# A change to a kernel

A Trainium2 kernel in raw Bass. Each change is traced through the code before it is run; then its result is given, and at the end why.

## The inputs

From the reference program:

~~~python
D_MODEL = 1024
BATCH = 1
SEQ = 1024
DEPTH = 1
N_MIXERS = 2
N_ATTN_LAYERS = (DEPTH + N_MIXERS - 1) // N_MIXERS
N_SSM_LAYERS = DEPTH // N_MIXERS
ATTN_HEAD_DIM = 64
ATTN_HEADS = D_MODEL // ATTN_HEAD_DIM
Q_BLOCK = 128
SSM_EXPAND = 2
SSM_D_INNER = SSM_EXPAND * D_MODEL
SSM_HEAD_DIM = 64
SSM_HEADS = SSM_D_INNER // SSM_HEAD_DIM
SSM_GROUPS = 8
SSM_STATE = 128
SSM_CONV = 4
SSM_CHUNK = 128
SSM_XBC = SSM_D_INNER + 2 * SSM_GROUPS * SSM_STATE
FFN_DIM = 2816
FFN_CONV = 3
PLE_DIM = 256
LN_EPS = 1e-5
RMS_EPS = 1e-5
DEEPNORM_ALPHA = (2 * DEPTH) ** 0.25
DEEPNORM_BETA = (8 * DEPTH) ** -0.25
RET_HEADS = 4
RET_HEAD_DIM = D_MODEL // 2 // RET_HEADS
RET_WIDTH = RET_HEADS * RET_HEAD_DIM
RET_CHUNK = 128
DN_HEADS = 4
DN_HEAD_DIM = D_MODEL // 2 // DN_HEADS
DN_WIDTH = DN_HEADS * DN_HEAD_DIM
DN_CHUNK = 64
CONV_WIDTH = 4
ROPE_THETA = 10000.0
N_GROUPS = 4
EXPERTS_PER_GROUP = 8
N_EXPERTS = N_GROUPS * EXPERTS_PER_GROUP
TOP_K = 2
D_EXPERT = D_MODEL // 2
N_MOD = 6
def setup_inputs(seed=0):
    out = dict(first_inputs(seed))
    for name, value in second_inputs(seed + 1).items():
        if name != "x":
            out[name + "_2"] = value
    return out
def setup_inputs(seed=0):
    import zlib
    import numpy as np
    out = dict(_drawn_inputs(seed))
    spreads = {}
    factors = {'ffn_conv_b': 3.982,
     'ple_b_gate': 8.0,
     'norm1_w_2': 3.395,
     'dn_norm_w_2': 6.807,
     'norm2_w_2': 2.821,
     'b_group_2': 8.701,
     'b_expert_2': 8.0,
     'final_norm_w_2': 26.423}
    for name, (base, spread) in spreads.items():
        noise = np.random.default_rng([zlib.crc32(name.encode()), seed]).standard_normal(out[name].shape)
        drawn = base * np.exp(spread * noise) if base else spread * noise
        out[name] = __import__('jax').numpy.asarray(drawn.astype(out[name].dtype))
    for name, factor in factors.items():
        out[name] = (out[name] * factor).astype(out[name].dtype)
    return out
~~~

## The kernel

This version passes the check below. Parts that the changes do not touch are left out, as marked.

~~~python
from contextlib import ExitStack
import numpy as np
import concourse.bass as bass
from concourse import mybir
F32 = mybir.dt.float32
F32R = mybir.dt.float32r
BF16 = mybir.dt.bfloat16
I32 = mybir.dt.int32
U32 = mybir.dt.uint32
ALU = mybir.AluOpType
ACT = mybir.ActivationFunctionType
AX_X = mybir.AxisListType.X
ds = bass.ds
P = 128
T = 1024
D = 1024
TT = T // P
DT = D // P
HALF = 512
NH = D // HALF
HEADS = 16
HD = 64
# ... lines 23 to 28 left out
EPS = 1e-6
MH = 4
MHD = 128
# ... lines 32 to 37 left out
TOP = 2
# ... lines 39 to 66 left out
def stage_values(nc, d, m):
    with ExitStack() as ctx:
        def sb(name, shape, dt=F32):
            return ctx.enter_context(nc.sbuf_tensor(name, shape, dt))
        def sem(name):
            return nc.alloc_semaphore(name)
# ... lines 73 to 90 left out
        ps = m.ps
# ... lines 92 to 189 left out
def stage_attention(nc, d, m):
    with ExitStack() as ctx:
        def sb(name, shape, dt=F32):
            return ctx.enter_context(nc.sbuf_tensor(name, shape, dt))
        def sem(name):
            return nc.alloc_semaphore(name)
# ... lines 196 to 202 left out
        inv = sb("inv", [P, 4])
# ... lines 204 to 208 left out
        turned, turned_out, inverted, o_out = (sem("p_turned"), sem("p_turned_out"), sem("inverted"),
                                               sem("o_out"))
        ps = m.ps
# ... lines 212 to 229 left out
        def _(pe):
            with pe.Fori(0, PAIRS // 2) as i:
                for s in range(2):
# ... lines 233 to 270 left out
                    def weigh(u):
                        head, t = u // TT, u % TT
                        pe.wait_ge(turned_out, base + u + 1)
                        pe.wait_ge(o_out, base + max(u - 1, 0))
                        group(pe, ps[:, 6 + u % 2, 0:HD],
                              [(probsT[:, u % 2, k, :], vp[:, s, k, head * HD:(head + 1) * HD])
                               for k in range(t + 1)]).then_inc(weighed[s], 1)
# ... lines 278 to 318 left out
        def _(act):
            with act.Fori(0, PAIRS // 2) as i:
                for s in range(2):
                    base = UNITS * (2 * i + s)
                    for n in range(4):
                        act.wait_ge(proj_bank, 4 * (2 * i + s) + n + 1)
                        j, h = n // 2, n % 2
                        act.activation(qk[:, s, j, h * HALF:(h + 1) * HALF], ps[:, n, :], ACT.Copy,
                                       scale=(HD ** -0.5 if j == 0 else 1.0)).then_inc(proj_out, 1)
                    for u in range(UNITS):
                        act.wait_ge(maxed, base + u + 1)
                        act.wait_ge(turned, base + max(u - 1, 0))
                        act.activation(probs[:, u % 2, 0:(u % TT + 1) * P],
                                       scores_at(u)[:, 0:(u % TT + 1) * P], ACT.Exp,
                                       bias=top[:, u % 4:u % 4 + 1],
                                       accum_out=total[:, u % 4:u % 4 + 1]).then_inc(exped, 1)
# ... lines 335 to 345 left out
        self.std = sb(name + "_std", [P, TT, 2])
# ... lines 347 to 349 left out
        self.var_done, self.rooted = sem(name + "_var_done"), sem(name + "_rooted")
        self.inverted, self.normed = sem(name + "_inverted"), sem(name + "_normed")
# ... lines 352 to 374 left out
def stage_attention_out(nc, d, m):
    with ExitStack() as ctx:
        def sb(name, shape, dt=F32):
            return ctx.enter_context(nc.sbuf_tensor(name, shape, dt))
        def sem(name):
            return nc.alloc_semaphore(name)
# ... lines 381 to 383 left out
        loaded, x_loaded = sem("ao_loaded"), sem("ao_x_loaded")
        turned, turned_out = sem("o_turned"), sem("oT_out")
        mixed, added = sem("ao_mixed"), sem("ao_added")
        x_turned, high_done, low_done = sem("ao_x_turned"), sem("x1_high_done"), sem("x1_low_done")
        spilled = sem("ao_x1_spilled")
        ps = m.ps
# ... lines 390 to 402 left out
        def _(pe):
# ... lines 404 to 409 left out
            for t in range(TT + 2):
# ... lines 411 to 417 left out
                if t >= 2:
# ... lines 419 to 421 left out
                    turn_tile(pe, ps, 4 + 2 * (t % 2), m.res[:, t - 2, :], m.ident[:]).then_inc(x_turned, 1)
        @block.vector
        def _(dve):
# ... lines 425 to 433 left out
            for t in range(TT):
                for n in range(NH):
                    half = m.res[:, t, n * HALF:(n + 1) * HALF]
                    dve.wait_ge(mixed, 2 * t + n + 1)
                    dve.scalar_tensor_tensor(half, half, ALPHA, ps[:, 2 * (t % 2) + n, :], ALU.mult,
                                             ALU.add).then_inc(added, 1)
                dve.wait_ge(added, 2 * t + 2)
# ... lines 441 to 446 left out
        def _(act):
            for t in range(TT + 2):
                if t < TT:
                    norm.on_scalar(act, t)
                if t >= 2:
                    act.wait_ge(x_turned, t - 1)
                    act.activation(m.x_high[:, :, (t - 2) * P:(t - 1) * P], two_banks(ps, 4 + 2 * (t % 2)),
                                   ACT.Copy).then_inc(high_done, 1)
# ... lines 455 to 459 left out
def stage_ffn_up(nc, d, m):
    with ExitStack() as ctx:
        def sb(name, shape, dt=F32):
            return ctx.enter_context(nc.sbuf_tensor(name, shape, dt))
        def sem(name):
            return nc.alloc_semaphore(name)
        TAPS = 3
# ... lines 467 to 471 left out
        gate = sb("ffn_gate", [P, 2, T])
        taps_loaded = sem("taps_loaded")
        loaded = sem("up_loaded")
# ... lines 475 to 477 left out
        gated = [sem("up_gated0"), sem("up_gated1")]
        ps = m.ps
# ... lines 480 to 506 left out
        def _(pe):
            with pe.Fori(0, FT // 2) as i:
                for s in range(2):
                    pe.wait_ge(gated[s], i)
# ... lines 511 to 519 left out
        def _(act):
            act.wait_ge(taps_loaded, 32)
            with act.Fori(0, FT // 2) as i:
                for s in range(2):
# ... lines 524 to 526 left out
                    act.activation(conv[:, s, :], g_of(s), ACT.Identity, bias=bias[:, ds(c, 1)],
                                   scale=taps[:, ds(c, 1), TAPS - 1]).then_inc(tap2, 1)
                    act.wait_ge(tap0, c + 1)
                    act.wait_ge(gated[s], i)
                    act.activation(gate[:, s, :], conv[:, s, :], ACT.Gelu).then_inc(gelued, 1)
        @block.vector
        def _(dve):
            dve.wait_ge(taps_loaded, 32)
            with dve.Fori(0, FT // 2) as i:
                for s in range(2):
# ... lines 537 to 545 left out
                    dve.tensor_tensor(m.hT[:, ds(c, 1), :].rearrange("p c t -> p (c t)"), gate[:, s, :], u_of(s),
                                      ALU.mult).then_inc(gated[s], 1)
def stage_ffn_down(nc, d, m):
    with ExitStack() as ctx:
        def sb(name, shape, dt=F32):
            return ctx.enter_context(nc.sbuf_tensor(name, shape, dt))
        def sem(name):
            return nc.alloc_semaphore(name)
# ... lines 554 to 559 left out
        loaded, w_high_done, w_split, h_high_done, h_split, multiplied = (two("down_" + n) for n in (
            "loaded", "w_high_done", "w_split", "h_high_done", "h_split", "multiplied"))
        g_loaded, summed, added = sem("ln2_loaded"), sem("down_summed"), sem("down_added")
        x_turned, x_turned_out = sem("x2_turned"), sem("x2_turned_out")
        x1_loaded = sem("down_x1_loaded")
        ps = m.ps
# ... lines 566 to 582 left out
        def _(sp):
# ... lines 584 to 588 left out
            sp.dma_start(m.res[:], d["x1_rows"]).then_inc(x1_loaded, 16)
# ... lines 590 to 594 left out
        def _(act):
            def high(half, s, k, before, first, last):
                if not (isinstance(before, int) and before == 0):
                    act.wait_ge(multiplied[s], before)
                act.activation(h_high[:, s], m.hT[:, at(k), half * HALF:(half + 1) * HALF]
                               .rearrange("p a t -> p (a t)"), ACT.Copy).then_inc(h_high_done[s], 1)
                act.wait_ge(loaded[s], 16 * before + 16)
                act.activation(w_high[:, s], w[:, s], ACT.Copy).then_inc(w_high_done[s], 1)
# ... lines 603 to 606 left out
            for t in range(TT):
                act.wait_ge(x_turned, t + 1)
                act.activation(m.xT[:, :, t * P:(t + 1) * P], two_banks(ps, 2 * (t % 2)),
                               ACT.Copy).then_inc(x_turned_out, 1)
# ... lines 611 to 622 left out
        def _(pe):
            def multiply(half, s, k, before, first, last):
                pe.wait_ge(h_split[s], before + 1)
                pe.wait_ge(w_split[s], before + 1)
                for t in range(BACK):
                    for n in range(NH):
                        if first and half:
                            pe.wait_ge(added, NH * t + n + 1)
                        c, cols = slice(t * P, (t + 1) * P), slice(n * HALF, (n + 1) * HALF)
# ... lines 632 to 639 left out
            for t in range(TT):
# ... lines 641 to 643 left out
                turn_tile(pe, ps, 2 * (t % 2), m.res[:, t, :], m.ident[:]).then_inc(x_turned, 1)
        @block.vector
        def _(dve):
# ... lines 647 to 651 left out
            for half in over_features(dve, low):
                if half == 0:
                    dve.wait_ge(x1_loaded, 16)
                for t in range(BACK):
                    for n in range(NH):
                        row = m.res[:, half * BACK + t, n * HALF:(n + 1) * HALF]
# ... lines 658 to 661 left out
                        dve.scalar_tensor_tensor(row, row, ALPHA, ps[:, NH * t + n, :], ALU.mult, ALU.add
                                                 ).then_inc(added, 1)
            dve.wait_ge(added, NH * TT)
            dve.wait_ge(g_loaded, 32)
            for t in range(TT):
                norm.on_vector(dve, m.res[:, t, :], t)
def stage_per_layer_input(nc, d, m):
    with ExitStack() as ctx:
        def sb(name, shape, dt=F32):
            return ctx.enter_context(nc.sbuf_tensor(name, shape, dt))
        def sem(name):
            return nc.alloc_semaphore(name)
# ... lines 674 to 680 left out
        loaded, p_loaded, c_loaded = sem("ple_loaded"), sem("ple_p_loaded"), sem("c_loaded")
        a_loaded = [sem(f"ada_loaded{n}") for n in range(N_MOD)]
        ada = [sem(f"ada_step{n}") for n in range(N_MOD)]
        summed, biased, gated, scaled, added = (sem("ple_summed"), sem("ple_biased"), sem("ple_gated"),
                                                sem("ple_scaled"), sem("ple_added"))
        c_silu = sem("c_silu")
        ps = m.ps
# ... lines 688 to 703 left out
        def _(pe):
            pe.wait_ge(p_loaded, 48)
            pe.wait_ge(loaded, 16 * NH)
            for t in range(TT):
                rows = slice(t * P, (t + 1) * P)
                for n in range(NH):
                    i = NH * t + n
                    b = 2 * (i % 4)
                    cols = slice(n * HALF, (n + 1) * HALF)
# ... lines 713 to 715 left out
                    group(pe, ps[:, b + 1, :], [(pT[:, k, rows], wp[:, k, cols]) for k in range(PLE // P)]
                          ).then_inc(summed, 1)
        @block.scalar
        def _(act):
            act.wait_ge(c_loaded, 16)
            act.activation(c[:], c[:], ACT.Silu).then_inc(c_silu, 1)
            for i in range(NH * TT):
                act.wait_ge(biased, i + 1)
                act.activation(z[:, i % 2], z[:, i % 2], ACT.Sigmoid).then_inc(gated, 1)
        @block.vector
        def _(dve):
            dve.wait_ge(p_loaded, 48)
            dve.wait_ge(c_silu, 1)
            def ada_product(j):
                k, n = j // N_MOD, j % N_MOD
                acc = m.mod[:, n * D:(n + 1) * D]
# ... lines 732 to 738 left out
            for i in range(NH * TT):
                t, n = i // NH, i % NH
                b = 2 * (i % 4)
                cols = slice(n * HALF, (n + 1) * HALF)
                dve.wait_ge(summed, i + 1)
                if i >= 2:
                    dve.wait_ge(added, i - 1)
                dve.tensor_tensor(z[:, i % 2], ps[:, b, :], bg[:, cols], ALU.add).then_inc(biased, 1)
                for j in range(PER_HALF * i, PER_HALF * (i + 1)):
                    ada_product(j)
                dve.wait_ge(gated, i + 1)
                dve.tensor_tensor(z[:, i % 2], z[:, i % 2], ps[:, b + 1, :], ALU.mult).then_inc(scaled, 1)
                dve.wait_ge(scaled, i + 1)
                dve.tensor_tensor(m.res[:, t, cols], m.res[:, t, cols], z[:, i % 2], ALU.add
                                  ).then_inc(added, 1)
def stage_modulation(nc, d, m):
    with ExitStack() as ctx:
        b = ctx.enter_context(nc.sbuf_tensor("b_ada", [P, N_MOD * D], F32))
        nw = ctx.enter_context(nc.sbuf_tensor("norm_w", [P, 2, D], F32))
        loaded, summed, added = (nc.alloc_semaphore(n)
# ... lines 759 to 767 left out
        def _(pe):
            for j in range(CH):
                if j >= 8:
                    pe.wait_ge(added, j - 7)
                pe.matmul(m.ps[:, j % 8, :], m.ones[:], m.mod[:, j * HALF:(j + 1) * HALF],
                          start=True, stop=True).then_inc(summed, 1)
        @block.vector
        def _(dve):
            dve.wait_ge(loaded, 48)
            for j in range(CH):
                cols = slice(j * HALF, (j + 1) * HALF)
                dve.wait_ge(summed, j + 1)
                dve.tensor_tensor(m.mod[:, cols], m.ps[:, j % 8, :], b[:, cols], ALU.add).then_inc(added, 1)
            dve.wait_ge(added, CH)
            for j in range(2):
                scale = m.mod[:, (3 * j + 1) * D:(3 * j + 2) * D]
                dve.scalar_tensor_tensor(scale, scale, 1.0, nw[:, j, :], ALU.add, ALU.mult)
def stage_modulated_norm(nc, d, m, name, second):
    with ExitStack() as ctx:
        def sb(name, shape, dt=F32):
            return ctx.enter_context(nc.sbuf_tensor(name, shape, dt))
        def sem(name):
            return nc.alloc_semaphore(name)
        square = sb(name + "_square", [P, D])
        ss = sb(name + "_ss", [P, TT])
        inv = sb(name + "_inv", [P, TT])
        h = sb(name + "_h", [P, 2, D])
        squared, meaned, rooted, inverted, scaled, shifted = (
            sem(name + "_" + n) for n in ("squared", "meaned", "rooted", "inverted", "scaled", "shifted"))
# ... lines 797 to 799 left out
        shift, scale = m.mod[:, j * D:(j + 1) * D], m.mod[:, (j + 1) * D:(j + 2) * D]
        block = ctx.enter_context(nc.Block())
        @block.scalar
        def _(act):
            for t in range(TT):
                if t:
                    act.wait_ge(squared, t)
                act.activation(square[:], m.res[:, t, :], ACT.Square, accum_out=ss[:, t:t + 1]
                               ).then_inc(squared, 1)
            act.wait_ge(meaned, 1)
            act.activation(ss[:], ss[:], ACT.Sqrt).then_inc(rooted, 1)
            for t in range(TT):
                act.wait_ge(turned, t + 1)
                act.activation(m.xT[:, :, t * P:(t + 1) * P], two_banks(m.ps, 2 * (t % 2)), ACT.Copy
                               ).then_inc(turned_out, 1)
        @block.vector
        def _(dve):
            dve.wait_ge(squared, TT)
            dve.tensor_scalar(ss[:], ss[:], 1.0 / D, EPS, ALU.mult, ALU.add).then_inc(meaned, 1)
            dve.wait_ge(rooted, 1)
            dve.reciprocal(inv[:], ss[:]).then_inc(inverted, 1)
            dve.wait_ge(inverted, 1)
            for t in range(TT):
# ... lines 823 to 827 left out
                dve.scalar_tensor_tensor(h[:, s], m.res[:, t, :], inv[:, t:t + 1], scale, ALU.mult, ALU.mult
# ... lines 829 to 847 left out
def stage_project_rows(nc, d, m):
    with ExitStack() as ctx:
        def sb(name, shape, dt=F32):
            return ctx.enter_context(nc.sbuf_tensor(name, shape, dt))
        def sem(name):
            return nc.alloc_semaphore(name)
        w = sb("w_rows", [P, 2, DT, HALF])
        wab = sb("w_ab", [P, DT, 2 * MH])
        loaded = [sem("rows_loaded0"), sem("rows_loaded1")]
        ab_loaded, summed, out, ab_summed = sem("ab_loaded"), sem("rows_summed"), sem("rows_out"), sem("ab_summed")
        ps = m.ps
# ... lines 859 to 882 left out
        def _(act):
            for n in range(ROW_CHUNKS):
                for t in range(TT):
# ... lines 886 to 889 left out
                    else:
                        act.activation(m.r_qkv[:, n - 2, t, :], ps[:, t, :], ACT.Copy).then_inc(out, 1)
            act.wait_ge(ab_summed, 1)
            act.activation(m.ab[:].rearrange("p t c -> p (t c)"), ps[:, 0, 0:TT * 2 * MH], ACT.Copy)
def stage_project_cols(nc, d, m):
    with ExitStack() as ctx:
        def sb(name, shape, dt=F32):
            return ctx.enter_context(nc.sbuf_tensor(name, shape, dt))
        def sem(name):
            return nc.alloc_semaphore(name)
        TAPS = 4
# ... lines 901 to 904 left out
        loaded = [sem("cols_loaded0"), sem("cols_loaded1")]
# ... lines 906 to 908 left out
        ps = m.ps
# ... lines 910 to 930 left out
        def _(act):
            act.wait_ge(taps_loaded, 16)
            with act.Fori(0, QKV // 2) as i:
                for s in range(2):
                    act.wait_ge(summed[s], i + 1)
                    act.wait_ge(silued[s], i)
                    act.activation(conv[:, s, :], sums(s), ACT.Identity,
                                   scale=taps[:, ds(2 * i + s, 1), TAPS - 1]).then_inc(tap3[s], 1)
# ... lines 939 to 956 left out
def stage_rotary_tables(nc, d, m):
    with ExitStack() as ctx:
        def sb(name, shape, dt=F32):
            return ctx.enter_context(nc.sbuf_tensor(name, shape, dt))
        def sem(name):
            return nc.alloc_semaphore(name)
# ... lines 963 to 968 left out
        loaded, step, folded = sem("pos_loaded"), sem("angle_step"), sem("angle_folded")
# ... lines 970 to 1008 left out
def stage_retention(nc, d, m):
    with ExitStack() as ctx:
        def sb(name, shape, dt=F32):
            return ctx.enter_context(nc.sbuf_tensor(name, shape, dt))
        def sem(name):
            return nc.alloc_semaphore(name)
# ... lines 1015 to 1026 left out
        loaded = sem("ret_loaded")
# ... lines 1028 to 1033 left out
        ps = m.ps
# ... lines 1035 to 1082 left out
        def _(pe):
            with pe.Fori(0, TT) as n:
# ... lines 1085 to 1095 left out
                for h in range(MH):
                    cols = slice(h * MHD, (h + 1) * MHD)
                    ins = pe.matmul(ps[:, 4, cols], kw[:, cols],
                                    m.r_qkv[:, 2, ds(n, 1), cols].rearrange("p a c -> p (a c)"),
# ... lines 1100 to 1104 left out
                for h in range(MH):
                    cols = slice(h * MHD, (h + 1) * MHD)
                    ins = pe.matmul(ps[:, 2, cols], kT[:, cols], qT[:, cols], start=True, stop=True)
# ... lines 1108 to 1111 left out
                for h in range(MH):
                    cols = slice(h * MHD, (h + 1) * MHD)
                    ins = group(pe, ps[:, 3, cols],
                                [(qwT[:, cols], state[:, cols]),
                                 (sT[:, cols], m.r_qkv[:, 2, ds(n, 1), cols].rearrange("p a c -> p (a c)"))])
                ins.then_inc(summed, 1)
        @block.scalar
        def _(act):
            with act.Fori(0, TT) as n:
# ... lines 1121 to 1123 left out
                act.activation(qT[:], ps[:, 0, :], ACT.Copy).then_inc(q_out, 1)
                act.activation(kT[:], ps[:, 1, :], ACT.Copy).then_inc(k_out, 1)
                act.wait_ge(summed, n + 1)
                act.activation(m.r_qkv[:, 0, ds(n, 1), :].rearrange("p a c -> p (a c)"), ps[:, 3, :], ACT.Copy
                               ).then_inc(o_out, 1)
def stage_head_norm(nc, d, m, name, raw, scratch, gate, weight):
    with ExitStack() as ctx:
        G = sum(r.shape[1] for r in raw)
        ss = ctx.enter_context(nc.sbuf_tensor(name + "_ss", [P, G], F32))
        inv = ctx.enter_context(nc.sbuf_tensor(name + "_inv", [P, G], F32))
        w = ctx.enter_context(nc.sbuf_tensor(name + "_w", [P, MHD], F32))
        squared, summed, meaned, rooted, inverted, loaded, scaled, weighed = (
            nc.alloc_semaphore(name + "_" + n)
            for n in ("squared", "summed", "meaned", "rooted", "inverted", "loaded", "scaled", "weighed"))
# ... lines 1138 to 1144 left out
        def _(act):
            for n, r in enumerate(raw):
                act.activation(scratch[n], r, ACT.Square).then_inc(squared, 1)
            act.wait_ge(meaned, 1)
            act.activation(ss[:], ss[:], ACT.Sqrt).then_inc(rooted, 1)
        @block.vector
        def _(dve):
            for n, r in enumerate(raw):
                dve.wait_ge(squared, n + 1)
                dve.tensor_reduce(ss[:, at[n]:at[n + 1]], scratch[n], AX_X, ALU.add).then_inc(summed, 1)
            dve.wait_ge(summed, len(raw))
            dve.tensor_scalar(ss[:], ss[:], 1.0 / MHD, EPS, ALU.mult, ALU.add).then_inc(meaned, 1)
            dve.wait_ge(rooted, 1)
            dve.reciprocal(inv[:], ss[:]).then_inc(inverted, 1)
            dve.wait_ge(inverted, 1)
            for n, r in enumerate(raw):
                by = inv[:, at[n]:at[n + 1]].unsqueeze(2).to_broadcast([P, r.shape[1], MHD])
# ... lines 1162 to 1168 left out
            for n, r in enumerate(raw):
                dve.wait_ge(scaled if weight is None else weighed, n + 1)
                dve.tensor_tensor(gate[n], gate[n], r, ALU.mult)
# ... lines 1172 to 1175 left out
def stage_delta_gates(nc, d, m):
    with ExitStack() as ctx:
        def sb(name, shape, dt=F32):
            return ctx.enter_context(nc.sbuf_tensor(name, shape, dt))
        def sem(name):
            return nc.alloc_semaphore(name)
# ... lines 1182 to 1185 left out
        square = sb("dn_square", [P, 2, T])
        loaded, step, exped, summed, sums_read, coef = (sem("dg_" + n) for n in (
            "loaded", "step", "exped", "summed", "sums_read", "coef"))
# ... lines 1189 to 1192 left out
        squared, square_summed, rooting, rooted, inverted, spread_out, normed = (sem("l2_" + n) for n in (
            "squared", "summed", "rooting", "rooted", "inverted", "spread_out", "normed"))
        picks_loaded = sem("l2_picks_loaded")
        ps = m.ps
# ... lines 1197 to 1208 left out
        def _(dve):
# ... lines 1210 to 1230 left out
            dve.tensor_scalar(root[:], ps[0:NORMED, 0:2, :].rearrange("p b n -> p (b n)"), EPS, None, ALU.add
                              ).then_inc(rooting, 1)
            dve.wait_ge(rooted, 1)
            dve.reciprocal(root[:], root[:]).then_inc(inverted, 1)
            for n in range(NORMED):
                dve.wait_ge(spread_out, n + 1)
                b = 2 + 2 * (n % 2)
                dve.tensor_tensor(m.qkv[:, n, :], m.qkv[:, n, :], ps[:, b:b + 2, :].rearrange("p b n -> p (b n)"),
                                  ALU.mult).then_inc(normed, 1)
        @block.scalar
        def _(act):
            act.wait_ge(step, 3)
            act.activation(soft[:], soft[:], ACT.Exp, scale=-1.0).then_inc(exped, 1)
# ... lines 1244 to 1251 left out
            for n in range(NORMED):
                if n >= 2:
                    act.wait_ge(square_summed, n - 1)
                act.activation(square[:, n % 2, :], m.qkv[:, n, :], ACT.Square).then_inc(squared, 1)
            act.wait_ge(rooting, 1)
            act.activation(root[:], root[:], ACT.Sqrt).then_inc(rooted, 1)
        @block.tensor
        def _(pe):
# ... lines 1260 to 1263 left out
            for n in range(NORMED):
                pe.wait_ge(squared, n + 1)
                for h in range(2):
                    ins = pe.matmul(ps[0:NORMED, h, :], pick[:, n, :], square[:, n % 2, h * HALF:(h + 1) * HALF],
                                    start=(n == 0), stop=(n == NORMED - 1))
                ins.then_inc(square_summed, 1)
            pe.wait_ge(inverted, 1)
            for n in range(NORMED):
                if n >= 2:
                    pe.wait_ge(normed, n - 1)
# ... lines 1274 to 1277 left out
def stage_delta(nc, d, m):
    with ExitStack() as ctx:
        def sb(name, shape, dt=F32):
            return ctx.enter_context(nc.sbuf_tensor(name, shape, dt))
        def sem(name):
            return nc.alloc_semaphore(name)
# ... lines 1284 to 1295 left out
        loaded, shrunk, state_done = sem("dn_loaded"), sem("dn_shrunk"), sem("dn_state_done")
# ... lines 1297 to 1302 left out
        masked, y_sum, y_out, w_sum, x_sum, w_done, x_done = (two("dn_" + n) for n in (
            "masked", "y_sum", "y_out", "w_sum", "x_sum", "w_done", "x_done"))
        wT_sum, wT_out, v_sum, v_out, o_sum, o_out, growth = (two("dn_" + n) for n in (
            "wT_sum", "wT_out", "v_sum", "v_out", "o_sum", "o_out", "growth"))
        ps = m.ps
# ... lines 1308 to 1311 left out
        def head(h):
            return slice(h * MHD, (h + 1) * MHD)
# ... lines 1314 to 1410 left out
        def _(act):
            with act.Fori(0, PAIRS_OF_CHUNKS) as i:
# ... lines 1413 to 1420 left out
                for level in range(1, LEVELS):
                    for s in range(2):
                        act.wait_ge(y_sum[s], LEVELS * i + level + 1)
                        act.activation(t[s]["y"], bank(s, 0), ACT.Copy).then_inc(y_out[s], 1)
                for s in range(2):
                    act.wait_ge(wT_sum[s], i + 1)
                    act.activation(t[s]["y"], bank(s, 0), ACT.Copy, scale=-1.0).then_inc(wT_out[s], 1)
                for s in range(2):
                    act.wait_ge(v_sum[s], i + 1)
                    act.activation(t[s]["X"], bank(s, 1), ACT.Copy).then_inc(v_out[s], 1)
                    act.wait_ge(o_sum[s], i + 1)
                    act.activation(m.qkv[:, 0:MH, ds((2 * i + s) * P, P)], heads_of(bank(s, 2)), ACT.Copy
                                   ).then_inc(o_out[s], 1)
        @block.tensor
        def _(pe):
            with pe.Fori(0, PAIRS_OF_CHUNKS) as i:
# ... lines 1437 to 1461 left out
                for level in range(LEVELS):
# ... lines 1463 to 1475 left out
                    for s in range(2):
                        pe.wait_ge(y_out[s], (LEVELS - 1) * i + level)
# ... lines 1478 to 1515 left out
def stage_mix_out(nc, d, m):
    with ExitStack() as ctx:
        def sb(name, shape, dt=F32):
            return ctx.enter_context(nc.sbuf_tensor(name, shape, dt))
        def sem(name):
            return nc.alloc_semaphore(name)
        w = sb("w_mix_out", [P, NH, DT, HALF])
        part = sb("mix_part", [P, 2, HALF])
        loaded, turned, turned_out, summed, gated, added = (sem("mix_" + n) for n in (
            "loaded", "turned", "turned_out", "summed", "gated", "added"))
        gate1 = m.mod[:, 2 * D:3 * D]
        ps = m.ps
# ... lines 1528 to 1533 left out
        def _(pe):
# ... lines 1535 to 1540 left out
            for i in range(NH * TT):
                t, n = i // NH, i % NH
                if i >= 4:
                    pe.wait_ge(gated, i - 3)
# ... lines 1545 to 1547 left out
        def _(act):
            for t in range(TT):
                act.wait_ge(turned, t + 1)
                act.activation(m.xT[:, :, t * P:(t + 1) * P], two_banks(ps, 2 * (t % 2)), ACT.Copy
                               ).then_inc(turned_out, 1)
        @block.vector
        def _(dve):
            for i in range(NH * TT):
                t, n = i // NH, i % NH
                cols = slice(n * HALF, (n + 1) * HALF)
                dve.wait_ge(summed, i + 1)
                if i >= 2:
                    dve.wait_ge(added, i - 1)
                dve.tensor_tensor(part[:, i % 2], ps[:, 4 + i % 4, :], gate1[:, cols], ALU.mult
                                  ).then_inc(gated, 1)
                dve.wait_ge(gated, i + 1)
                dve.tensor_tensor(m.res[:, t, cols], m.res[:, t, cols], part[:, i % 2], ALU.add
                                  ).then_inc(added, 1)
def stage_route(nc, d, m):
    with ExitStack() as ctx:
        def sb(name, shape, dt=F32):
            return ctx.enter_context(nc.sbuf_tensor(name, shape, dt))
        def sem(name):
            return nc.alloc_semaphore(name)
# ... lines 1572 to 1584 left out
        e_top = sb("e_top", [P, TOP, TT])
        e_hot = sb("e_hot", [P, TOP, TT, PER_GROUP])
# ... lines 1587 to 1589 left out
        hot = sb("hot", [P, TOP, TT, EXPERTS])
# ... lines 1591 to 1595 left out
        slot_f = sb("slot_f", [P, TOP, TT])
# ... lines 1597 to 1599 left out
        loaded, summed, exped, ranked, slots_ready = (sem("route_" + n) for n in (
            "loaded", "summed", "exped", "ranked", "slots_ready"))
# ... lines 1602 to 1605 left out
        ps = m.ps
# ... lines 1607 to 1609 left out
        def _(sp):
# ... lines 1611 to 1617 left out
            sp.wait_ge(scattered, 16 * TOP * TT)
            sp.dma_start(table[:], d["slot_token"].rearrange("(b p) a -> b (p a)", p=P)).then_inc(read_back, 16)
        @block.gpsimd
        def _(pool):
# ... lines 1622 to 1624 left out
            for j in range(TOP):
# ... lines 1626 to 1649 left out
        def _(dve):
# ... lines 1651 to 1687 left out
            for j in range(TOP):
# ... lines 1689 to 1694 left out
            then(dve.reciprocal(g_prob[:], g_sum[:]))
            then(dve.tensor_scalar(g_sum[:], second[:], 1.0, None, ALU.add))
            then(dve.reciprocal(g_sum[:], g_sum[:]))
            then(dve.tensor_tensor(m.gate[:, 0, :], g_prob[:], g_sum[:], ALU.mult))
            then(dve.tensor_tensor(m.gate[:, 1, :], m.gate[:, 0, :], second[:], ALU.mult))
# ... lines 1700 to 1717 left out
            for j in range(TOP):
# ... lines 1719 to 1722 left out
                                   iota[:, 0:BLOCKS].unsqueeze(2).to_broadcast([P, BLOCKS, EXPERTS]),
                                   ALU.is_le))
            then(dve.tensor_reduce(owner[:], before_end[:], AX_X, ALU.add))
            then(dve.tensor_scalar(owner[:], owner[:], float(EXPERTS - 1), None, ALU.min))
            dve.tensor_copy(m.owner[:], owner[:])
            then(dve.tensor_scalar(blocks[:], end, 0.5, 0.25 - 1.0, ALU.mult, ALU.add))
            then(dve.tensor_scalar(blocks[:], blocks[:], ROUND, ROUND, ALU.add, ALU.subtract))
            dve.tensor_copy(m.last_pair[:], blocks[:, EXPERTS - 1:EXPERTS])
            dve.memset(m.slot_token[:, BLOCKS:], 0.0)
            dve.wait_ge(turned, 1)
            dve.tensor_copy(m.slot_token[:, 0:BLOCKS], ps[:, 3, 0:BLOCKS])
def stage_experts(nc, d, m):
    with ExitStack() as ctx:
        def sb(name, shape, dt=F32):
            return ctx.enter_context(nc.sbuf_tensor(name, shape, dt))
        def sem(name):
            return nc.alloc_semaphore(name)
# ... lines 1740 to 1745 stand in the diff
        index = [sb("slot_index0", [P, 1], U32), sb("slot_index1", [P, 1], U32)]
        tiles = [m.xT[:, k, :] for k in range(DT)]
        x = tiles[0:2]
        xT = [tiles[2].rearrange("p (k n) -> p k n", n=P), tiles[3].rearrange("p (k n) -> p k n", n=P)]
        y = tiles[4:6]
        hid = [tiles[6][:, 0:DE], tiles[6][:, DE:2 * DE]]
        hidT = [tiles[7][:, 0:DE], tiles[7][:, DE:2 * DE]]
        w13_loaded, w2_loaded, indexed, gathered, stored = (two("moe_" + n) for n in (
            "w13_loaded", "w2_loaded", "indexed", "gathered", "stored"))
        x_turned, x_out, up, silued, hid_done, hid_turned, hidT_out, down, y_out = (sem("moe_" + n) for n in (
            "x_turned", "x_out", "up", "silued", "hid_done", "hid_turned", "hidT_out", "down", "y_out"))
        ps = m.ps
        block = ctx.enter_context(nc.Block())
        def over_pairs(eng, body):
            last = eng.value_load(m.last_pair[0:1, 0:1], min_val=SLOTS_MIN // (2 * P) - 1,
                                  max_val=BLOCKS // 2 - 1)
            for s in range(2):
# ... lines 1763 to 1783 left out
        def _(pool):
            def gather(b, s, nth):
# ... lines 1786 to 1788 left out
                pool.indirect_dma_start(x[s], None, d["h2_rows"],
                                        bass.IndirectOffsetOnAxis(ap=index[s][:], axis=0)
                                        ).then_inc(gathered[s], 16)
# ... lines 1792 to 1798 left out
            for s in range(2):
                pool.wait_ge(gathered[s], 16 * last + 32)
# ... lines 1801 to 1803 left out
        def _(pe):
            def turn_x(s, count):
                pe.wait_ge(gathered[s], 16 * count)
                turn_tile(pe, ps, 0, x[s], m.ident[:]).then_inc(x_turned, 1)
            def multiply_down(b, o, nth):
                pe.wait_ge(hidT_out, b + 1)
                pe.wait_ge(w2_loaded[o], 16 * nth)
                earlier(pe, y_out, NH * b)
# ... lines 1812 to 1835 left out
        def _(act):
            def store(b, o):
                act.wait_ge(y_out, NH * b + NH)
                act.dma_start(d["y_rows"][ds(b * P, P), :], y[o]).then_inc(stored[o], 16)
            def step(i, s):
                o, b = 1 - s, 2 * i + s
                act.wait_ge(up, 2 * b + 1)
                earlier(act, hid_turned, b - 1)
                act.activation(hid[s], ps[:, 2, :], ACT.Silu).then_inc(silued, 1)
                act.wait_ge(x_turned, b + 2)
                earlier(act, up, 2 * b)
                act.activation(xT[o], two_banks(ps, 0), ACT.Copy).then_inc(x_out, 1)
                act.wait_ge(hid_turned, b + 1)
                earlier(act, down, 2 * (b - 1))
                act.activation(hidT[s], ps[:, 4, :], ACT.Copy).then_inc(hidT_out, 1)
                if not (isinstance(i, int) and b == 0):
                    store(b - 1, o)
            act.wait_ge(x_turned, 1)
            act.activation(xT[0], two_banks(ps, 0), ACT.Copy).then_inc(x_out, 1)
            last = over_pairs(act, step)
            store(2 * last + 1, 1)
        @block.vector
        def _(dve):
            def copy_out(b, o, before):
# ... lines 1860 to 1866 stand in the diff
                dve.wait_ge(up, 2 * b + 2)
                dve.tensor_tensor(hid[s], hid[s], ps[:, 3, :], ALU.mult).then_inc(hid_done, 1)
                if not (isinstance(i, int) and b == 0):
                    copy_out(b - 1, 1 - s, i - 1 + s)
            last = over_pairs(dve, step)
            copy_out(2 * last + 1, 1, last)
def stage_final(nc, d, m, out):
    with ExitStack() as ctx:
        def sb(name, shape, dt=F32):
# ... lines 1876 to 1935 stand in the diff
            for t in range(TT):
                sp.wait_ge(normed, t + 1)
                sp.dma_start(out[:, t, :], m.res[:, t, :]).then_inc(stored, 16)
            sp.wait_ge(stored, 16 * TT)
class Memory:
    pass
CONSTS = ["ident", "ones", "upto", "before", "ahead"]
def retention_tables():
    log_gamma = np.log1p(-(2.0 ** (-5.0 - np.arange(MH))))
    j, i = np.meshgrid(np.arange(P), np.arange(P), indexing="ij")
    scale = MHD ** -0.5
    rel = np.maximum(i - j, 0)
    decay = np.where(i >= j, np.exp(log_gamma[:, None, None] * rel), 0.0) * scale
    qdecay = np.broadcast_to(np.exp(log_gamma[:, None, None] * (i[None] + 1.0)), (MH, P, P))
    sdecay = np.broadcast_to(np.exp(log_gamma * P)[:, None, None], (MH, P, P))
    tables = np.stack([decay, qdecay, sdecay]).transpose(2, 0, 1, 3).reshape(P, 3, MW)
    kdecay = np.exp(log_gamma[None, :] * (P - 1 - np.arange(P))[:, None]) * scale
# ... lines 1953 to 1963 left out
def build_program(nc, d, out):
    with ExitStack() as ctx:
        m = Memory()
        m.ps = ctx.enter_context(nc.psum_tensor("ps", [P, 8, HALF], F32))
        m.consts = ctx.enter_context(nc.sbuf_tensor("consts", [P, P * len(CONSTS)], F32))
        m.consts_loaded = ctx.enter_context(nc.semaphore("consts_loaded"))
        m.ident, m.ones, m.upto, m.before, m.ahead = (
            m.consts[:, n * P:(n + 1) * P] for n in range(len(CONSTS)))
        def sb(stack, name, shape, dt=F32, side=None):
            return stack.enter_context(nc.sbuf_tensor(name, shape, dt, side=side))
# ... lines 1974 to 1977 left out
        m.mod = sb(ctx, "mod", [P, N_MOD * D])
        stage_per_layer_input(nc, d, m)
        second_block(nc, d, m, sb, out)
def first_block(nc, d, m, sb, ctx):
    right = ExitStack()
    with ExitStack() as s1:
        m.v = sb(s1, "v", [P, TT, D])
        m.res = m.v
# ... lines 1986 to 1996 left out
    with ExitStack() as s1:
# ... lines 1998 to 2001 left out
        m.res = sb(ctx, "res", [P, TT, D], F32, "right")
# ... lines 2003 to 2005 left out
def second_block(nc, d, m, sb, out):
# ... lines 2007 to 2035 left out
    with ExitStack() as s1:
        m.gate = sb(s1, "gate", [P, TOP, TT])
        m.slot = sb(s1, "slot", [P, TOP, TT], U32)
# ... lines 2039 to 2049 left out
def l2_tables():
    n = 2 * MH
    eye = np.eye(n, dtype=np.float32)
    scale = np.where(np.arange(n) < MH, MHD ** -0.5, 1.0).astype(np.float32)
    pick = np.broadcast_to(eye[None], (P, n, n))
    spread = np.broadcast_to((eye * scale)[:, :, None], (n, n, P))
# ... lines 2056 to 2128 left out
~~~

## The check

Each version is built for the chip and then run in the instruction-level simulator with its race detector on. The run must end, and the outputs must be finite and agree with the reference within bounds. A version can fail by a data race, a semaphore race, a deadlock, NaN or inf, wrong values, a read of memory that it has not written, or a refusal by the build. The simulator fills memory that was never written with NaN and refuses most reads of bytes that still belong to an earlier tile.

## Change 1, to the kernel above

~~~diff
--- before.py
+++ after.py
@@ -1740,6 +1740,7 @@
         def two(name):
             return [sem(name + "0"), sem(name + "1")]
         HT = DE // P
+        gate2 = m.mod[:, 5 * D:6 * D]
         w13 = sb("w13", [P, 2, 2, DT, DE])
         w2 = sb("w2", [P, 2, HT, D])
         spare = sb("moe_spare", [P, 1])
@@ -1860,7 +1861,8 @@
                 earlier(dve, stored[o], 16 * before)
                 for n in range(NH):
                     dve.wait_ge(down, 2 * b + n + 1)
-                    dve.tensor_copy(y[o][:, n * HALF:(n + 1) * HALF], ps[:, 5 + n, :]).then_inc(y_out, 1)
+                    cols = slice(n * HALF, (n + 1) * HALF)
+                    dve.tensor_tensor(y[o][:, cols], ps[:, 5 + n, :], gate2[:, cols], ALU.mult).then_inc(y_out, 1)
             def step(i, s):
                 b = 2 * i + s
                 dve.wait_ge(silued, b + 1)
@@ -1876,60 +1878,67 @@
             return ctx.enter_context(nc.sbuf_tensor(name, shape, dt))
         def sem(name):
             return nc.alloc_semaphore(name)
-        y = [[sb(f"y{j}{s}", [P, D]) for s in range(2)] for j in range(TOP)]
-        square = sb("fin_square", [P, D])
+        DEEP = 4
+        y = [[sb(f"y{j}{s}", [P, D]) for s in range(DEEP)] for j in range(TOP)]
+        square = sb("fin_square", [P, 2, D])
         ss = sb("fin_ss", [P, TT])
+        std = sb("fin_std", [P, TT])
         inv = sb("fin_inv", [P, TT])
         w = sb("fin_w", [P, D])
-        gathered = [sem("fin_gathered0"), sem("fin_gathered1")]
+        gathered = [sem(f"fin_gathered{s}") for s in range(DEEP)]
         loaded, first, gated, added, squared, meaned, rooted, inverted, normed, stored = (
             sem("fin_" + n) for n in ("loaded", "first", "gated", "added", "squared", "meaned",
                                       "rooted", "inverted", "normed", "stored"))
-        gate2 = m.mod[:, 5 * D:6 * D]
         block = ctx.enter_context(nc.Block())
         @block.gpsimd
         def _(pool):
             for t in range(TT):
-                s = t % 2
-                if t >= 2:
-                    pool.wait_ge(added, t - 1)
+                s = t % DEEP
+                if t >= DEEP:
+                    pool.wait_ge(added, t - DEEP + 1)
                 for j in range(TOP):
                     pool.indirect_dma_start(y[j][s][:], None, d["y_rows"],
                                             bass.IndirectOffsetOnAxis(ap=m.slot[:, j, t:t + 1], axis=0)
                                             ).then_inc(gathered[s], 16)
         @block.vector
         def _(dve):
-            for t in range(TT):
-                s = t % 2
-                dve.wait_ge(gathered[s], 16 * TOP * (t // 2 + 1))
-                dve.tensor_scalar(y[0][s][:], y[0][s][:], m.gate[:, 0, t:t + 1], None, ALU.mult
-                                  ).then_inc(first, 1)
+            def normalize(t):
+                dve.wait_ge(squared, t + 1)
+                dve.tensor_scalar(ss[:, t:t + 1], ss[:, t:t + 1], 1.0 / D, EPS, ALU.mult, ALU.add
+                                  ).then_inc(meaned, 1)
+                dve.wait_ge(rooted, t + 1)
+                dve.reciprocal(inv[:, t:t + 1], std[:, t:t + 1]).then_inc(inverted, 1)
+                dve.wait_ge(inverted, t + 1)
+                dve.scalar_tensor_tensor(m.res[:, t, :], m.res[:, t, :], inv[:, t:t + 1], w[:], ALU.mult,
+                                         ALU.mult).then_inc(normed, 1)
+            dve.wait_ge(loaded, 16)
+            for t in range(TT):
+                s = t % DEEP
                 dve.wait_ge(first, t + 1)
                 dve.scalar_tensor_tensor(y[0][s][:], y[1][s][:], m.gate[:, 1, t:t + 1], y[0][s][:], ALU.mult,
                                          ALU.add).then_inc(gated, 1)
-                dve.wait_ge(gated, 2 * t + 1)
-                dve.tensor_tensor(y[0][s][:], y[0][s][:], gate2, ALU.mult).then_inc(gated, 1)
-                dve.wait_ge(gated, 2 * t + 2)
+                dve.wait_ge(gated, t + 1)
                 dve.tensor_tensor(m.res[:, t, :], m.res[:, t, :], y[0][s][:], ALU.add).then_inc(added, 1)
-            dve.wait_ge(squared, TT)
-            dve.tensor_scalar(ss[:], ss[:], 1.0 / D, EPS, ALU.mult, ALU.add).then_inc(meaned, 1)
-            dve.wait_ge(rooted, 1)
-            dve.reciprocal(inv[:], ss[:]).then_inc(inverted, 1)
-            dve.wait_ge(inverted, 1)
-            dve.wait_ge(loaded, 16)
-            for t in range(TT):
-                dve.scalar_tensor_tensor(m.res[:, t, :], m.res[:, t, :], inv[:, t:t + 1], w[:], ALU.mult,
-                                         ALU.mult).then_inc(normed, 1)
+                if t:
+                    normalize(t - 1)
+            normalize(TT - 1)
         @block.scalar
         def _(act):
-            for t in range(TT):
+            def weigh(t):
+                act.wait_ge(gathered[t % DEEP], 16 * TOP * (t // DEEP + 1))
+                act.activation(y[0][t % DEEP][:], y[0][t % DEEP][:], ACT.Copy, scale=m.gate[:, 0, t:t + 1]
+                               ).then_inc(first, 1)
+            weigh(0)
+            for t in range(TT):
+                if t + 1 < TT:
+                    weigh(t + 1)
                 act.wait_ge(added, t + 1)
-                if t:
-                    act.wait_ge(squared, t)
-                act.activation(square[:], m.res[:, t, :], ACT.Square, accum_out=ss[:, t:t + 1]
+                if t >= 2:
+                    act.wait_ge(squared, t - 1)
+                act.activation(square[:, t % 2], m.res[:, t, :], ACT.Square, accum_out=ss[:, t:t + 1]
                                ).then_inc(squared, 1)
-            act.wait_ge(meaned, 1)
-            act.activation(ss[:], ss[:], ACT.Sqrt).then_inc(rooted, 1)
+                act.wait_ge(meaned, t + 1)
+                act.activation(std[:, t:t + 1], ss[:, t:t + 1], ACT.Sqrt).then_inc(rooted, 1)
         @block.sync
         def _(sp):
             sp.dma_start(w[:], d["final_norm_w"].partition_broadcast(P)).then_inc(loaded, 16)
~~~

### Trace

1. The diff, in order.
   - `stage_experts` gains `gate2 = m.mod[:, 5 * D:6 * D]`, a view and not an allocation.
   - `copy_out` turns its copy from `ps[:, 5 + n, :]` into a multiply by `gate2[:, cols]`, still incrementing `y_out`.
   - `stage_final` gets four slots per `y[j]`, a two-slot `square`, a `std` tile and four `gathered` semaphores. Its own `gate2` goes.
   - The pool loop uses `t % DEEP` and waits for `added` at `t - DEEP + 1`.
   - Vector loses the first weighting and the gate2 multiply, and normalizes tile t-1 after adding tile t.
   - Scalar gains `weigh(t)` and takes the square root column by column.

2. Who writes gate2's bytes before the experts read them? `stage_modulation` does: `dve.tensor_tensor(m.mod[:, cols], m.ps[:, j % 8, :], b[:, cols], ALU.add)` covers the whole width in 512-column chunks, columns 5120 to 6143 among them. Its later in-place step touches only columns 1024..2047 and 4096..5119. `m.mod` is entered on the outer `ctx` of `build_program`, so it lives through the experts, and the old final stage read the same slice still later. Each stage opens its own Block after that one.

3. Is the new multiply legal and ordered? Its inputs are PSUM bank 5 or 6 and SBUF. The Trainium skill's PSUM page allows a VectorE instruction one PSUM tensor input, and here there is just one. With n = 0 and 1, `cols` is 0..511 and 512..1023, inside `y[o]`, which is 1024 wide because `tiles` slices `m.xT` and T = D. The retained lines are `earlier(dve, stored[o], 16 * before)` and `dve.wait_ge(down, 2 * b + n + 1)`. The first frees `y[o]`, the second makes the bank ready. The increment count is still two per block, which is what the scalar store waits for with `NH * b + NH`.

4. Arithmetic: the old result was res + gate2·(g0·y0 + g1·y1). The new one is res + g0·(y0·gate2) + g1·(y1·gate2). gate2 varies by column and g by token, so the two are equal up to fp32 rounding.

5. Space: per partition, `y` is now 8 × 4 KiB = 32 KiB, `square` 8 KiB, `w` 4 KiB, and the three small tiles 96 bytes: about 44 KiB, some 20 KiB more than before. `stage_experts` holds `w13` at 2·2·8·512·4 = 64 KiB and `w2` at 32 KiB in its own ExitStack, released before the final stage. The final stage therefore asks for less than half of what the experts had. Two semaphores are added net. The overview gives 256 per core, and the total cannot be formed because many declarations are left out.

6. Gather slots. Trips t = 0..3 fill slots 0..3 without a wait. At t = 4 the pool waits `added` ≥ 1, at t = 7 `added` ≥ 4. Does `added` = 1 free every reader of slot 0? The scalar weigh of tile 0 ends in `first` = 1, Vector waits for that, reads y[1][0] and y[0][0], increments `gated`, waits `gated` ≥ 1, and adds. The increment of `added` follows all of these, so tile 4's gathers are behind them.

7. Can increments of two tiles mix on one `gathered[s]`? The DMA page warns about two transfers in flight sharing a semaphore. For slot 0 the two gathers of tile 0 total 32, and `weigh(0)` demands 16·2·1 = 32, both in full. Tile 4's pair is issued only after `added` = 1, which lies after that wait, and `weigh(4)` demands 64. An early increment of the later pair cannot satisfy the earlier threshold.

8. Vector now reads `y[1][s]` with no wait of its own on `gathered`. `weigh` waits on the full 32, which includes the j = 1 gather, before its activation; that activation's completion increments `first`, and Vector waits `first` ≥ t + 1. The order runs through Scalar and is complete.

9. Is the activation legal? `ACT.Copy` with `scale=m.gate[:, 0, t:t + 1]` is a [P,1] fp32 operand. The ScalarE page says scale may be an immediate or a [128,1] per-partition pointer, without confining that to some functions. In-place use reads and writes the same elements in the same order. The tables page mentions special operand handling for Copy without describing it, which leaves a small residue of doubt. `m.gate` itself was written in `stage_route`, two Blocks earlier.

10. Deadlock, by hand. Scalar issues `weigh(0)`, `weigh(1)`, then waits `added` 1. Vector at t = 0 needs `first` 1 and gives `added` 1, with no normalize. Scalar squares tile 0 and waits `meaned` 1. Vector at t = 1 needs `first` 2, already issued ahead of that wait, gives `added` 2, then enters `normalize(0)`: `squared` 1, `meaned` 1, `rooted` 1. Scalar then does `weigh(2)`.
   - Middle, t = 4: Scalar issues `weigh(5)`, which needs the pool's trip 5, gated by `added` 2, long met. Vector at t = 5 needs `first` 6, supplied by that weigh.
   - Last: Scalar at t = 7 skips weigh, waits `added` 8, squares, waits `meaned` 8. Vector's closing `normalize(7)` waits `squared` 8 and supplies it. Nothing circular.

11. Scratch and statistics. `square[:, t % 2]` is rewritten at t = 2 after `squared` ≥ 1, so tile 0's square has finished; at t = 7 after 6, so tile 5's has. Vector's `ss` column t is used after `squared` t+1, Scalar's Sqrt after `meaned` t+1, `std` after `rooted` t+1, `inv` after `inverted` t+1. The VectorE page says that a same-engine scalar operand read without a semaphore is stale; `dve.wait_ge(inverted, t + 1)` supplies one. Neighbouring columns written by Scalar meanwhile are other bytes.

12. `m.res[:, t, :]`: the add precedes Square through `added` t+1, Square precedes the in-place scale through `squared` t+1, and the store waits `normed` t+1. `w` is covered by `dve.wait_ge(loaded, 16)`, moved before the loop; the sync queue issues that load before its normed waits. All counting semaphores have one incrementing engine, in order; `gated` drops to one per tile and its wait drops to `t + 1`.

13. Weighing: no ordering gap, unwritten read or cycle was found. The riskiest new access is Vector's read of `y[1][s]` without a direct gather wait, closed by `act.wait_ge(gathered[t % DEEP], 16 * TOP * (t // DEEP + 1))` feeding `first`. The pointer scale on Copy and the unseen semaphore total remain minor build risks. The forecast is a pass.

Verdict before the run: it passes the check (chance of passing: 86 in 100).

### Result

The version passed the check. It also gave the right result on a Trainium2 chip.

## Why change 1 passed

A near version failed with a data race:

~~~text
RaceCondition: Single-core race (core 0)
WRITE(y00) without proper synchronization with prior op READ(y00) which is DVE instruction #1578, but this WRITE is only synchronized with DVE instructions through #1577. The current op is SDMA packets on SWDGE queue 0 (qPoolDynamic) engines 0,1,2,3,4,5,6,7,8,9,10,11,12,13,14,15 (#63 on engine 0).
Prior Instruction I-8469 : DVE TensorTensor wait:S[fin_gated]>=1 out=[dt.float32@res_set:[[8192, 128], [1, 1024]]] in=[dt.float32@res_set:[[8192, 128], [1, 1024]], dt.float32@y00_set:[[1024, 128], [1, 1024]]] op=AluOpType.add  update:S[fin_added]++1
[cut]
~~~

From that version to this one:

~~~diff
--- before.py
+++ after.py
@@ -1896,5 +1896,5 @@
                 s = t % DEEP
                 if t >= DEEP:
-                    pool.wait_ge(gated, t - DEEP + 1)
+                    pool.wait_ge(added, t - DEEP + 1)
                 for j in range(TOP):
                     pool.indirect_dma_start(y[j][s][:], None, d["y_rows"],
~~~

The easiest place to break is reuse of a gather slot. From t = 4 on, the pool's gathers overwrite `y[0][s]` and `y[1][s]` while Vector may still be reading the tile four trips back.

`pool.wait_ge(added, t - DEEP + 1)` keeps it right. At t = 4 it demands `added` ≥ 1. That increment rides on `dve.tensor_tensor(m.res[:, t, :], m.res[:, t, :], y[0][s][:], ALU.add).then_inc(added, 1)`, the last reader of the slot. The weighing and the `scalar_tensor_tensor` lie before it through `first` and `gated`.

The near version waits on `gated` instead. With one increment per tile, `gated` fires when the `scalar_tensor_tensor` ends, before the add has read `y[0][s]`. The message shows this: the prior READ(y00) is DVE #1578, the add that waits `S[fin_gated]>=1` and updates `fin_added`. The SWDGE write is ordered only through #1577, likely the instruction that incremented `gated`.

The rule, from the code and the message: a slot that another engine reads may be refilled only after a wait that shows its last reader complete.

The trace in hindsight. The forecast was right, and step 6 decided it: it asks whether `added` = 1 frees every reader of slot 0 and follows `first`, `gated` and the add.

One false statement, in step 12: "All counting semaphores have one incrementing engine". `gathered[s]` is raised by DMA completions, which the Trainium skill's DMA page spreads over up to 16 SDMA engines; step 7's argument, full counts with the next pair behind `added`, is what protects it. The other counts hold on recount: 44 KiB, 20 KiB growth, `added` 1 and 4.

The result settles the doubts on the pointer scale of `ACT.Copy` in step 9 and the semaphore total in step 5. Step 2's stage order and step 3's `earlier` rested partly on left-out lines.

To carry over. When a change deepens gather buffers and reshapes the chain of vector steps on a slot, check that the refill waits on the semaphore of the slot's last reader, not on that of an earlier step in the chain.
